# A change to a kernel

A Trainium2 kernel in raw Bass. Each change is traced through the code before it is run; then its result is given, and at the end why.

## The inputs

From the reference program:

~~~python
D_MODEL = 1024
BATCH = 1
SEQ = 256
DEPTH = 2
GRID_W = 64
CTX_LEN = 256
HEAD_DIM = 64
Q_BLOCK = 128
ROPE_THETA = 10000.0
EPS = 1e-6
M_INIT = -1e30
M_HEADS = 4
M_HEAD_DIM = 128
M_WIDTH = M_HEADS * M_HEAD_DIM
M_CHUNK = 128
CONV_K = 3
G_HEADS = 8
G_KV_HEADS = 2
W_HEADS = 8
W_KV_HEADS = 2
WINDOW = 128
N_HEADS = 8
NB_ROWS = 8
NB_COLS = 16
N_BRANCH = 4
BRANCH_WIDTH = 512
N_EXPERTS = 32
N_GROUPS = 4
EXPERTS_PER_GROUP = N_EXPERTS // N_GROUPS
TOP_K = 2
D_EXPERT = 512
MOE_BLOCK = 128
PROJ_WIDTHS = (M_WIDTH, M_WIDTH, M_WIDTH, M_WIDTH, 4 * M_HEADS,
               G_HEADS * HEAD_DIM, G_KV_HEADS * HEAD_DIM, G_KV_HEADS * HEAD_DIM,
               W_HEADS * HEAD_DIM, W_KV_HEADS * HEAD_DIM, W_KV_HEADS * HEAD_DIM,
               N_HEADS * HEAD_DIM, N_HEADS * HEAD_DIM, N_HEADS * HEAD_DIM,
               N_BRANCH * D_MODEL)
N_PROJ = sum(PROJ_WIDTHS)
kernel_name = 'hybrid_mlstm_gqa_swa_natten_moe_dit_block'
_drawn_inputs = setup_inputs
def setup_inputs(seed: int = 0) -> dict:
    key = jax.random.key(seed)
    ks = jax.random.split(key, 32)
    f32 = jnp.float32
    L, D = DEPTH, D_MODEL
    def nrm(k, shape, scale):
        return jax.random.normal(k, shape, f32) * scale
    gate_base = jnp.array([-1.0, 3.0], f32).reshape(1, 1, 2, 1)
    return {
        'x': nrm(ks[0], (BATCH, SEQ, D), 1.0),
        'c': nrm(ks[1], (BATCH, D), 1.0),
        'ctx': nrm(ks[2], (BATCH, CTX_LEN, D), 1.0),
        'c_ctx': nrm(ks[3], (D,), 1.0),
        'w_mod': nrm(ks[4], (L, D, 6 * D), 0.5 * D ** -0.5),
        'b_mod': nrm(ks[5], (L, 6 * D), 0.02),
        'norm1_g': 1.0 + nrm(ks[6], (L, D), 0.05),
        'norm2_g': 1.0 + nrm(ks[7], (L, D), 0.05),
        'w_in': nrm(ks[8], (L, D, N_PROJ), D ** -0.5),
        'm_conv_w': nrm(ks[9], (L, CONV_K, 2 * M_WIDTH), CONV_K ** -0.5),
        'm_conv_b': nrm(ks[10], (L, 2 * M_WIDTH), 0.02),
        'm_gate_b': gate_base + nrm(ks[11], (L, 2, 2, M_HEADS), 0.2),
        'm_norm_g': 1.0 + nrm(ks[12], (L, M_WIDTH), 0.05),
        'g_qnorm': 1.0 + nrm(ks[13], (L, HEAD_DIM), 0.05),
        'g_knorm': 1.0 + nrm(ks[14], (L, HEAD_DIM), 0.05),
        'w_sink': nrm(ks[15], (L, W_HEADS), 0.5),
        'n_rel_bias': nrm(ks[16], (L, N_HEADS, 2 * NB_ROWS - 1, 2 * NB_COLS - 1), 0.5),
        'w_branch': nrm(ks[17], (L, N_BRANCH, BRANCH_WIDTH, D), BRANCH_WIDTH ** -0.5),
        'w_out': nrm(ks[18], (L, D, D), D ** -0.5),
        'w_router': nrm(ks[19], (D, N_EXPERTS), D ** -0.5),
        'router_bias': nrm(ks[20], (N_EXPERTS,), 0.01),
        'e_gate': nrm(ks[21], (L, N_EXPERTS, D, D_EXPERT), D ** -0.5),
        'e_up': nrm(ks[22], (L, N_EXPERTS, D, D_EXPERT), D ** -0.5),
        'e_down': nrm(ks[23], (L, N_EXPERTS, D_EXPERT, D), D_EXPERT ** -0.5),
        'final_g': 1.0 + nrm(ks[24], (D,), 0.05),
    }
def setup_inputs(seed=0):
    import zlib
    import numpy as np
    out = dict(_drawn_inputs(seed))
    spreads = {}
    factors = {'m_conv_b': 12.215,
     'g_qnorm': 3.029,
     'g_knorm': 2.696,
     'w_sink': 30.399,
     'n_rel_bias': 3.141}
    for name, (base, spread) in spreads.items():
        noise = np.random.default_rng([zlib.crc32(name.encode()), seed]).standard_normal(out[name].shape)
        drawn = base * np.exp(spread * noise) if base else spread * noise
        out[name] = __import__('jax').numpy.asarray(drawn.astype(out[name].dtype))
    for name, factor in factors.items():
        out[name] = (out[name] * factor).astype(out[name].dtype)
    return out
~~~

## The kernel

This version passes the check below. Parts that the changes do not touch are left out, as marked.

~~~python
from contextlib import ExitStack
import numpy as np
import concourse.bass as bass
from concourse import mybir
F32 = mybir.dt.float32
I32 = mybir.dt.int32
U32 = mybir.dt.uint32
ALU = mybir.AluOpType
ACT = mybir.ActivationFunctionType
AX = mybir.AxisListType
P = 128
D = 1024
SEQ = 256
CTX = 256
TOK = SEQ + CTX
L = 2
GRID_W = 64
HD = 64
MD = 128
MH = 4
KT_D = D // P
EXPERTS = 32
GROUPS = 4
PER_GROUP = EXPERTS // GROUPS
DE = 512
EPS = 1e-6
NEG = -1e30
# ... lines 28 to 34 stand in the diff
REL_H = 2 * NB_ROWS - 1
WIDTHS = (("mq", 512), ("mk", 512), ("mv", 512), ("mo", 512), ("mif", 16), ("gq", 512), ("gk", 128), ("gv", 128),
          ("wq", 512), ("wk", 128), ("wv", 128), ("nq", 512), ("nk", 512), ("nv", 512), ("gate", 4096))
COL = {}
_at = 0
for _n, _w in WIDTHS:
    COL[_n] = _at
    _at += _w
N_PROJ = _at
CAP = (96, 64)
TILED = (False, True)
N_PAR = 16 * (4 + L * 8)
EMPTY = 1 << 20
N_TOK = (TOK, SEQ)
N_BLK = tuple(-(-N_TOK[l] // CAP[l]) for l in range(L))
CONST_COLS = {}
_at = 0
for _n, _w in (("ident", P), ("from_here", P), ("up_to_here", P), ("before", P), ("ones", P), ("fwd", 3 * P),
               ("bwd", 3 * P), ("colmask", GRID_W), ("cos", 64), ("sin", 64), ("expert", EXPERTS),
               ("falling", EXPERTS), ("gfalling", GROUPS)):
    CONST_COLS[_n] = (_at, _at + _w)
    _at += _w
N_CONST = _at
def shape_constants():
    c = np.zeros((P, N_CONST), np.float32)
    def put(name, value):
        a, b = CONST_COLS[name]
        c[:, a:b] = value
    p = np.arange(P)[:, None]
    f = np.arange(P)[None, :]
    put("ident", p == f)
    put("from_here", f >= p)
    put("up_to_here", f <= p)
    put("before", p < f)
    put("ones", 1.0)
    zero, full = np.zeros((P, P)), np.full((P, P), NEG)
    put("fwd", np.concatenate([zero, np.where(f <= p, 0.0, NEG), full], 1))
# ... lines 72 to 97 left out
def rows(l):
    return P if l < L - 1 else HALF
# ... lines 100 to 186 left out
def hybrid_moe_kernel(nc, ins, out):
# ... lines 188 to 190 left out
    with ctx:
# ... lines 192 to 197 left out
        HT = sb("HT", [P, KT_D, TOK])
# ... lines 199 to 227 left out
        OT_A = ext[:, 10240:12288].rearrange("p (j n) -> p j n", j=4)
        OT_B = br(6144, 2048).rearrange("p (j n) -> p j n", j=4)
        OT = {"A": OT_A, "D": OT_B, "B": OT_A, "C": OT_B}
# ... lines 231 to 239 left out
        SET = {"A": S0, "D": S1, "B": S0, "C": S1}
        QT, KT, V = S0["QT"], S0["KT"], S0["V"]
        O = br(6144, 2048).rearrange("p (t n) -> p t n", t=4)
        WK = 8192
        CBS = br(WK, 2048).rearrange("p (b d n) -> p b d n", b=2, d=2)
        DW = scr[:, 0:2048].rearrange("p (b d n) -> p b d n", b=2, d=2)
        A_P = scr[:, 2048:3072].rearrange("p (b n) -> p b n", b=2)
        A_PT = scr[:, 3072:4096].rearrange("p (b n) -> p b n", b=2)
        A_TMP = DW[:, 0, 0, :]
        PB = br(WK, 1024).rearrange("p (b n) -> p b n", b=2)
        PTP = br(WK + 1024, 1024).rearrange("p (b n) -> p b n", b=2)
        EB = br(WK + 2048, 1536).rearrange("p (h n) -> p h n", h=4)
# ... lines 252 to 257 left out
        CS = {"mod_a": br(2048, 1024).rearrange("p (k m) -> p k m", k=KT_D)}
# ... lines 259 to 262 left out
        XE = br(6144, 2048).rearrange("p (b n) -> p b n", b=2)
        YS = br(8192, 2048).rearrange("p (b n) -> p b n", b=2)
# ... lines 265 to 273 left out
        OVA = HT[:, :, :].rearrange("p k n -> p (k n)")
        OVB = scr[:, 0:4096]
        YG = OVA.rearrange("p (b n) -> p b n", b=4)
# ... lines 277 to 302 left out
        low = [ctx.enter_context(nc.psum_tensor(f"bank{i}", [P, 512], F32)) for i in range(4)]
        SP_ = ctx.enter_context(nc.psum_tensor("score_banks", [P, 2, 512], F32))
        PT_ = ctx.enter_context(nc.psum_tensor("turned_banks", [P, 2, 512], F32))
        ps = low + [SP_[:, i, :] for i in range(2)] + [PT_[:, i, :] for i in range(2)]
# ... lines 307 to 318 left out
        dense_free = [sem(f"dense_free{i}") for i in range(N_DENSE)]
# ... lines 320 to 355 left out
        o_full = sem("o_full")
        o_done = sem("o_done")
# ... lines 358 to 365 left out
        pair_done = sem("pair_done")
# ... lines 367 to 435 left out
        for l in range(L):
# ... lines 437 to 445 left out
            def add_block(key, src, width, stage, n, slot=None, l=l):
                if slot is None:
                    slot = sum(1 for k in BLOCK if k[0] == l) % (2 if key[1] in LATE else N_SLOT)
                parts = src if isinstance(src, list) else [(slice(0, P), src)]
# ... lines 450 to 463 left out
            def add_value(b):
                wb = ins["w_branch"][l, BRANCHES.index(b)]
                if b in "AD":
                    src = wb.rearrange("(k p) n -> p k n", p=P)
                else:
                    src = [(slice(s_ * HALF, s_ * HALF + HALF), wb[s_ * 256:s_ * 256 + 256, :].rearrange("(j c) n -> c j n", j=4))
                           for s_ in range(2)]
                add_block((l, "val" + b), src, D, "val" + b, 8)
# ... lines 472 to 482 left out
            for b in "BC":
                for j in range(len(sum_blocks(l, b))):
                    m, n = sum_blocks(l, b)[j]
                    first, last = sum_span(l, b, j)
                    for hf in range(2):
                        half_used[hf] += 1
                        HALF_BLOCK[l, b, j, hf] = 16 * half_used[hf]
                        src = ins["w_mod"][m][hf * 512:hf * 512 + 512, n * 512:n * 512 + 512].rearrange("(k p) n -> p k n", p=P)
                        free_at, wait = half_user[hf]
                        todo.append((free_at, len(todo), half_view(hf), src, wait, half_full[hf]))
# ... lines 493 to 532 left out
        def dense_wait(eng, g):
            eng.wait_ge(dense_full, g + 1)
            return ps[g % N_DENSE]
        block = ctx.enter_context(nc.Block())
        @block.sync
        def _(sp):
            sp.dma_start(craw[:, 0, :], ins["c"]).then_inc(c_loaded, 16)
            sp.dma_start(craw[:, 1, :], ins["c_ctx"]).then_inc(c_loaded, 16)
            for l in range(L):
                for at, (dst, src, wait, arrived) in enumerate(blocks[l]):
                    if wait:
                        sp.wait_ge(*wait)
                    sp.dma_start(dst, src).then_inc(arrived, 16)
                    if (l, at) == (0, 1):
                        sp.dma_start(X[0:HALF, :, :], ins["x"][0].rearrange("(t p) d -> p t d", p=HALF)).then_inc(x_loaded, 16)
                        sp.dma_start(X[HALF:P, :, :], ins["ctx"][0].rearrange("(t p) d -> p t d", p=HALF)).then_inc(x_loaded, 16)
                def load_expert(c, e, par):
                    if isinstance(e, int):
                        src = ins[("e_gate", "e_up", "e_down")[c]][l, e:e + 1]
                    else:
                        src = ins[("e_gate", "e_up", "e_down")[c]][l, bass.ds(e, 1)]
                    src = src.rearrange("a (p k) n -> p (a k) n" if c < 2 else "a (k p) n -> p (a k) n", p=P)
                    sp.dma_start(slot_view(3 * par + c, 512 if c < 2 else D), src).then_inc(w_full[3 * par + c], 16)
# ... lines 556 to 596 left out
            rows_out = out[0].rearrange("(t p) d -> p t d", p=HALF)
            for u in range(2):
                sp.wait_ge(fin_ready, u + 1)
                for h in range(2):
                    t = 2 * h + u
                    sp.dma_start(rows_out[:, t:t + 1, :], HTOK[h * HALF:h * HALF + HALF, u:u + 1, :]).then_inc(out_stored, 16)
            sp.wait_ge(out_stored, 64)
        @block.gpsimd
        def _(pool):
# ... lines 606 to 609 left out
            def par(dst, src):
                pool.dma_start(dst, src).then_inc(par_loaded, 16)
# ... lines 612 to 640 left out
            for l in range(L):
                PN = rows(l)
# ... lines 643 to 645 left out
                for hh in range(2):
                    if hh:
                        pool.wait_ge(bias_used, l + 1)
                    for half in range(2):
                        for h in range(4):
                            off = ((l * 8 + hh * 4 + h) * REL_H + (4 + 1 - half)) * REL_W + NB_COLS - GRID_W
                            src = bass.AP(rel.tensor, rel.offset + off, [[1, GRID_W], [REL_W, 6], [1, GRID_W]])
                            dst = EB[half * HALF:half * HALF + HALF, h, :].rearrange("p (r c) -> p r c", r=6)
                            pool.dma_start(dst, src).then_inc(bias_loaded, 16)
# ... lines 655 to 657 left out
                def store_row(b, j):
# ... lines 659 to 661 left out
                    for s_ in range(2):
                        pool.dma_start(mod_dram[m][s_:s_ + 1, n * 512:n * 512 + 512],
                                       ROW[s_ * HALF:s_ * HALF + 1, :]).then_inc(row_stored, 16)
# ... lines 665 to 670 left out
                for s_ in range(2 if l < L - 1 else 1):
                    rows_ = slice(s_ * HALF, s_ * HALF + HALF)
                    pool.dma_start(MODB[rows_, :], mod_dram[l][s_, 2 * D:5 * D].partition_broadcast(HALF)).then_inc(mod_loaded, 16)
                    if l < L - 1:
                        pool.dma_start(GA2[rows_, :], mod_dram[l][s_, 5 * D:6 * D].partition_broadcast(HALF)).then_inc(mod_loaded, 16)
# ... lines 676 to 732 left out
                def fetch_outputs(rows_):
                    if l < L - 1:
                        for t in range(4):
                            for k in range(2):
                                at = dest_i[:, l, 4 * k + t:4 * k + t + 1].bitcast(U32)
                                dst = (XE, YS)[k][:, t, :] if t < 2 else YG[:, 2 * (t - 2) + k, :]
                                pool.indirect_dma_start(dst, None, rows_, bass.IndirectOffsetOnAxis(at, 0)).then_inc(yg_full[t], 16)
# ... lines 740 to 746 left out
                with pool.If(most > cap):
# ... lines 748 to 753 left out
                    with pool.Fori(1, N_BLK[l]) as b:
                        with pool.Fori(0, EXPERTS) as e:
                            have = pool.value_load(cnt_i[0:1, l, bass.ds(e, 1)], min_val=0, max_val=TOK)
                            with pool.If(have > b * cap):
# ... lines 758 to 766 left out
                                for c, w in enumerate(("e_gate", "e_up", "e_down")):
                                    if c == 2:
                                        wait_alone(pool, (ov_g, n + 1))
                                    dst = (OVA, OVB, OVA)[c].rearrange("p (k n) -> p k n", k=8 if c < 2 else 4)
                                    order = "a (p k) n -> p (a k) n" if c < 2 else "a (k p) n -> p (a k) n"
                                    src = ins[w][l, bass.ds(e, 1)].rearrange(order, p=P)
                                    pool.dma_start(dst, src).then_inc(ov_w[c], 16)
# ... lines 774 to 785 left out
        def _(act):
# ... lines 787 to 789 left out
            def evac(g, dst, src, func=ACT.Copy, scale=1.0):
                bank = dense_wait(act, g)
                act.activation(dst, src(bank), func, scale=scale).then_inc(dense_free[g % N_DENSE], 1)
# ... lines 793 to 799 left out
            for l in range(L):
                PN = rows(l)
# ... lines 802 to 817 left out
                for t in range(4):
                    for hf in range(2):
                        dst = HT[:, 4 * hf:4 * hf + 4, :].rearrange("p k (s t c) -> p k s t c", s=2, t=4)[:, :, :, t, :]
                        evac(G[l, "ht", 2 * t + hf], dst,
# ... lines 822 to 836 left out
                def pt_evac(a, w):
                    act.wait_ge(pt_full, a + 1)
                    dst = A_PT[:, a % 2, :]
                    if a >= 2:
                        act.wait_ge(o_full, a - 1)
                    act.activation(dst[:, 0:w], ps[6 + a % 2][:, 0:w], ACT.Copy).then_inc(pt_ready[a % 2], 1)
                for t in range(qt):
                    evac(G[l, "mo", t], SGO[:, t, :], lambda b: b[:, :], ACT.Tanh, scale=0.5)
                def spread_evac(h):
                    if h >= 2:
                        act.wait_ge(cb_used, MH * l + h - 1)
                    for d in range(2):
                        g = G[l, "cb", 2 * h + d]
                        evac(g, CBS[:, h % 2, d, :], lambda b: b[:, :])
                        act.wait_ge(dense_free[g % N_DENSE], (g // N_DENSE + 1))
                    act.sem_inc(cb_ready, 1)
                def out_transposed(b):
                    for t in range(qt):
                        evac(G[l, "ot" + b, t], OT[b][:, :, t * P:t * P + P],
# ... lines 856 to 904 left out
                def attention(b, sqrt_at=None):
                    c0, todo = ITEMS[l, b]
                    n = len(todo)
                    def turned_copy(i):
# ... lines 909 to 913 left out
                        act.activation(PTP[:, :, 0:w], PT_[:, :, 0:w], ACT.Copy).then_inc(pair_pt, 1)
# ... lines 915 to 952 left out
                def scored(t):
                    g = G[l, "router", t]
                    bank = dense_wait(act, g)
                    act.activation(RTR[0:PN, 32 * t:32 * t + 32], bank[0:PN, 0:32], ACT.Sigmoid).then_inc(dense_free[g % N_DENSE], 1)
                    act.wait_ge(dense_free[g % N_DENSE], g // N_DENSE + 1)
# ... lines 958 to 975 left out
                def gated(n):
                    act.wait_ge(g_full, n)
                    act.wait_ge(hid_ready, n)
                    act.activation(SE[:, 0:hw], ps[2][:, 0:hw], ACT.Silu).then_inc(sg_ready, 1)
# ... lines 980 to 982 left out
                with act.If(most > cap):
                    with act.Fori(1, N_BLK[l]) as b:
                        with act.Fori(0, EXPERTS) as e:
                            have = act.value_load(cnt_i[0:1, l, bass.ds(e, 1)], min_val=0, max_val=TOK)
                            with act.If(have > b * cap):
                                n = act.snap(n_ov, min_val=0, max_val=4096)
                                act.wait_ge(ov_g, n + 1)
                                act.activation(SE[:, 0:hw], ps[2][:, 0:hw], ACT.Silu).then_inc(ov_sg, 1)
# ... lines 991 to 997 left out
        def _(pe):
            emitted = [0]
            def dense(g, mms):
                assert g == emitted[0], (g, emitted)
                emitted[0] += 1
                if g >= N_DENSE:
                    pe.wait_ge(dense_free[g % N_DENSE], g // N_DENSE)
                bank = ps[g % N_DENSE]
# ... lines 1006 to 1025 left out
            for l in range(L):
                PN = rows(l)
                qt = q_tiles(l)
                NQ = qt * P
                def modulation_sum(b, j):
                    pe.wait_ge(acc_ready, sum_index(l, b, j) + 1)
                    both = l < L - 1
                    def mms(bank):
                        for s in range(2):
                            at = s * HALF if both else 0
                            m = pe.matmul(bank[at:at + HALF, :], ones[:, 0:HALF], ACC[:, s, :],
# ... lines 1037 to 1067 left out
                def evacuated(last):
                    for g in range(last - N_DENSE + 1, last + 1):
                        pe.wait_ge(dense_free[g % N_DENSE], g // N_DENSE + 1)
# ... lines 1071 to 1113 left out
                def value(b, ft):
# ... lines 1115 to 1119 left out
                    def mms(bank):
                        for k in range(4):
                            m = pe.matmul(bank[:, 0:NQ], wb[:, k, ft * P:ft * P + P], OT[b][:, k, 0:NQ],
# ... lines 1123 to 1127 left out
                        name, j = fill_groups(l, b)[k]
                        if name[:4] == "gate":
                            gate(b, j)
                        elif name[:3] == "val":
                            value(name[3], j)
                        elif name in ("nq", "nk"):
                            project_features(l, name, weights(pe, (l, name)), (j,), NQ if name == "nq" else TOK)
                        elif name == "nv":
                            project_tokens(l, name, weights(pe, (l, name)), (j,), 512)
                        elif name in ("gq", "wq"):
                            project_tokens(l, name, weights(pe, (l, name)), (j,), 512)
                        elif name in ("gkv", "wkv"):
                            project_tokens(l, name, weights(pe, (l, name[0] + "k")), (j,), 256)
                def pairs(b):
                    c0, todo = ITEMS[l, b]
                    n = len(todo)
                    QT_, KT_, V_, KT1, KV = (SET[b][x] for x in ("QT", "KT", "V", "KT1", "KV"))
                    def scores(i):
                        j, q = todo[i]
                        c = c0 + i
                        lo = 0 if q < 2 else 256
                        if c:
                            pe.wait_ge(pair_exp, c)
                        for hf in range(2):
                            s = hf * HD
                            k_ = KT_[s:s + HD, j, lo:512] if b == "D" else KT1[s:s + HD, lo:512]
                            m = pe.matmul(SP_[:, hf, lo:512], QT_[s:s + HD, j, q * P:q * P + P], k_, start=True, stop=True)
                        m.then_inc(pair_scored, 1)
                    def turn(i):
                        c = c0 + i
                        pe.wait_ge(pair_p, c + 1)
                        if c:
                            pe.wait_ge(pair_pt, c)
                        for hf in range(2):
                            for k in range(4 if todo[i][1] < 2 else 2):
                                m = pe.transpose(PT_[:, hf, k * P:k * P + P], PB[:, hf, k * P:k * P + P], ident)
                        m.then_inc(pair_turned, 1)
                    def values(i):
# ... lines 1166 to 1179 stand in the diff
                        if i:
                            turn(i - 1)
                        if i < n:
                            scores(i)
                        if i == n and b in "DB":
                            operands_transposed("B" if b == "D" else "C")
                        if b == "D" and i == TURN_A:
                            out_transposed("A")
                        groups = due(l, b, i)
                        half = (len(groups) + 1) // 2
                        fill(b, groups[:half])
                        for j in sums_at(l, b, i):
                            modulation_sum(b, j)
                        if i:
                            values(i - 1)
                        fill(b, groups[half:])
                def attention():
                    a0, todo = ITEMS[l, "A"]
                    n = len(todo)
                    QT_, KT_, V_ = (SET["A"][x] for x in ("QT", "KT", "V"))
                    def scores(i):
                        h, q = todo[i]
                        a = a0 + i
                        lo = 0 if q < 2 else 256
                        if a >= 2:
                            pe.wait_ge(p_ready, a - 1)
                        bank = ps[4 + a % 2]
                        cols = slice(q * P, q * P + P)
                        pe.matmul(bank[:, lo:512], QT_[:, h, cols], KT_[:, h, lo:512], start=True, stop=True).then_inc(s_full, 1)
                    def turn(i):
                        h, q = todo[i]
                        a = a0 + i
                        pe.wait_ge(p_ready, a + 1)
                        if parity_count(a, a % 2):
                            pe.wait_ge(pt_ready[a % 2], parity_count(a, a % 2))
                        src = A_P[:, a % 2, :]
                        nk = 4 if q < 2 else 2
                        for k in range(nk):
                            m = pe.transpose(ps[6 + a % 2][:, k * P:k * P + P], src[:, k * P:k * P + P], ident)
                        m.then_inc(pt_full, 1)
                    def values(i):
# ... lines 1221 to 1232 stand in the diff
                        if i < n:
                            scores(i)
                        if 1 <= i <= n:
                            turn(i - 1)
                        if 2 <= i <= n + 1:
                            values(i - 2)
                        if i < n and spread_head(l, i) is not None:
                            spread(spread_head(l, i))
                        fill("A", due(l, "A", i))
                pe.wait_ge(cc_ready, l + 1)
                spread(0)
                pe.wait_ge(act_evac, 8 * (l + 1))
                evacuated(G[l, "mv", 3])
                attention()
                evacuated(G[l, "nv", 3])
                pairs("D")
                evacuated(G[l, "ktB", 0])
                pairs("B")
                evacuated(G[l, "ktC", 0])
                pairs("C")
                for ft in range(8):
                    value("C", ft)
                pe.wait_ge(mg_done, 32 * (l + 1))
                wo = [weights(pe, (l, "out", n)) for n in range(2)]
                def out_tile(t):
                    if l < L - 1:
                        for n in range(2):
                            def mms(bank):
                                for k in range(KT_D):
                                    m = pe.matmul(bank[:, :], MG[:, k, t * P:t * P + P], wo[n][:, k, :], start=k == 0, stop=k == KT_D - 1)
                                return m
                            dense(G[l, "out", 2 * t + n], mms)
                    else:
                        def mms(bank):
                            for k in range(KT_D):
                                for n in range(2):
                                    m = pe.matmul(bank[n * HALF:n * HALF + HALF, :], MG[:, k, t * HALF:t * HALF + HALF], wo[n][:, k, :],
# ... lines 1270 to 1313 left out
                def turn_tokens(par, pn):
                    xe = XE[0:cap, par, :].rearrange("c (p k) -> c k p", k=KT_D)
                    for k in range(KT_D):
                        m = pe.transpose(ps[k // 4][:, (k % 4) * cap:(k % 4) * cap + cap], xe[:, k, :], ident[0:cap, 0:cap])
                    return m
                XTv = XT[:, 0:8 * cap].rearrange("p (k c) -> p k c", k=8)
                def hidden(bank, w):
                    if TILED[l]:
                        for k in range(KT_D):
                            for hf in range(2):
                                m = pe.matmul(ps[bank][hf * HALF:hf * HALF + cap, 0:256], XTv[:, k, :],
                                              w[:, k, hf * 256:hf * 256 + 256], start=k == 0, stop=k == KT_D - 1)
                        return m
                    for f in range(4):
                        for k in range(KT_D):
                            for hf in range(2):
                                rows_ = slice(hf * HALF, hf * HALF + HALF)
                                m = pe.matmul(ps[bank][rows_, f * cap:f * cap + cap],
                                              w[:, k, f * P + hf * HALF:f * P + hf * HALF + HALF], XTv[:, k, :],
                                              start=k == 0, stop=k == KT_D - 1)
                    return m
                def down(n, w, par):
                    hv = HID[:, par, 0:4 * cap].rearrange("p (f c) -> p f c", f=4)
                    for f in range(4):
                        m = pe.matmul(ps[4 + n][0:cap, :], hv[:, f, :], w[:, f, n * 512:n * 512 + 512],
                                      start=f == 0, stop=f == 3)
                    return m
                def down_held(w, par):
                    hv = HID[:, par, 0:4 * cap].rearrange("p (f c) -> p f c", f=4)
                    for f in range(4):
                        for hf in range(2):
                            m = pe.matmul(ps[4][hf * HALF:hf * HALF + HALF, :], hv[:, f, 0:HALF], w[:, f, hf * 512:hf * 512 + 512],
                                          start=f == 0, stop=f == 3)
                    m.then_inc(y_full, 1)
                    for f in range(4):
                        for t in range(4):
                            m = pe.matmul(ps[5][t * 32:t * 32 + 32, 0:256], hv[:, f, HALF:cap], w[:, f, t * 256:t * 256 + 256],
                                          start=f == 0, stop=f == 3)
                    m.then_inc(y_full, 1)
                def turn_hidden(par):
                    for c in range(2):
                        m = pe.transpose(ps[6][:, c * P:c * P + P], HID[:, par, c * P:c * P + P], ident)
                    return m
                def down_tiled(w):
                    for f in range(4):
                        lhs = HT2[:, f % 2, (f // 2) * HALF:(f // 2) * HALF + HALF]
                        for hf in range(2):
                            m = pe.matmul(ps[4][hf * HALF:hf * HALF + HALF, :], lhs, w[:, f, hf * 512:hf * 512 + 512],
# ... lines 1362 to 1444 left out
        def _(dve):
# ... lines 1446 to 1448 left out
            def free(g, ins_):
                ins_.then_inc(dense_free[g % N_DENSE], 1)
            def free_step(g, ins_):
                ins_.then_inc(dense_free[g % N_DENSE], 1)
                dve.wait_ge(dense_free[g % N_DENSE], g // N_DENSE + 1)
            sum_ops = [0]
            dve.wait_ge(csil_ready, 1)
            def spread_c(stage):
                for s in range(2):
                    dst = CS[stage][:, :, s * HALF:s * HALF + HALF]
                    last = dve.tensor_copy(dst, csil[:, s, :].unsqueeze(2).to_broadcast([P, KT_D, HALF]))
# ... lines 1460 to 1475 left out
            for l in range(L):
                PN = rows(l)
                qt = q_tiles(l)
                NQ = qt * P
                def modulated(dst, pn, t, scale, shift, done):
                    step(dve.scalar_tensor_tensor(out=dst[0:pn, t, :], in0=X[0:pn, t, :], scalar=rstd[0:pn, t:t + 1],
                                                  in1=scale[0:pn, :], op0=ALU.mult, op1=ALU.mult))
                    dve.tensor_tensor(dst[0:pn, t, :], dst[0:pn, t, :], shift[0:pn, :], ALU.add).then_inc(done, 1)
                def mod_arrived(n):
                    g = G[l, "mod_a", n]
                    dve.wait_ge(dense_free[g % N_DENSE], g // N_DENSE + 1)
# ... lines 1487 to 1507 left out
                for t in range(4):
                    dve.tensor_tensor(HTOK[:, t, :], HTOK[:, t, :], MODA[:, 0:D], ALU.add).then_inc(h_ready, 1)
                if l == 0:
                    dve.wait_ge(par_loaded, N_PAR)
                    step(dve.tensor_scalar(nsink[:, :, :], sink[:, :, :], -1.0, None, ALU.mult))
                for n in range(8):
                    T_ = (QT if n < 4 else KT)[:, n % 4, :]
                    segs = 2 if (n >= 4 or NQ == TOK) else 1
                    g = G[l, "mq" if n < 4 else "mk", n % 4]
                    bank = dense_wait(dve, g)
                    w3 = segs * 256
                    def seg(ap, a, b_):
                        return ap[:, 0:w3].rearrange("p (s c) -> p s c", s=segs)[:, :, a:b_]
                    if n == 0:
                        dve.wait_ge(h_ready, 4 * l + 4)
                    step(dve.tensor_scalar(T_[:, 0:w3], bank[:, 0:w3], conv_w[:, l, 1, n:n + 1], conv_b[:, l, n:n + 1],
                                           ALU.mult, ALU.add))
                    step(dve.scalar_tensor_tensor(out=seg(T_, 1, 256), in0=seg(bank, 0, 255), scalar=conv_w[:, l, 0, n:n + 1],
                                                  in1=seg(T_, 1, 256), op0=ALU.mult, op1=ALU.add))
                    free_step(g, dve.scalar_tensor_tensor(out=seg(T_, 0, 255), in0=seg(bank, 1, 256),
                                                          scalar=conv_w[:, l, 2, n:n + 1], in1=seg(T_, 0, 255),
                                                          op0=ALU.mult, op1=ALU.add))
                    dve.sem_inc(conv_ready, 1)
                for t in range(4):
                    g = G[l, "mif", t]
                    bank = dense_wait(dve, g)
                    free_step(g, dve.tensor_tensor(ifb[:, t, :], bank[:, 0:16], gate_b[:, l, :], ALU.add))
                gv = ifb[:, :, :].rearrange("p t (d g h) -> p t d g h", d=2, g=2)
                step(dve.tensor_copy(fx.rearrange("p t (d h) -> p t d h", d=2), gv[:, :, :, 1, :]))
                dve.scalar_tensor_tensor(out=fabs, in0=fx, scalar=-1.0, in1=fx, op0=ALU.mult, op1=ALU.max).then_inc(fabs_ready, 1)
                dve.wait_ge(fln_ready, l + 1)
                dve.scalar_tensor_tensor(out=lf, in0=fx, scalar=0.0, in1=fe, op0=ALU.min, op1=ALU.subtract).then_inc(lf_ready, 1)
                for t in range(4):
                    g = G[l, "cum", t]
                    bank = dense_wait(dve, g)
                    step(dve.tensor_copy(bb[:, t, :], bank[:, 0:8]))
                    free_step(g, dve.tensor_tensor(cc[:, t, :].rearrange("p (d h) -> p d h", d=2), gv[:, t, :, 0, :],
                                                   bank[:, 0:8].rearrange("p (d h) -> p d h", d=2), ALU.subtract))
# ... lines 1546 to 1552 stand in the diff
                    h, q = todo[i]
                    own = 0 if q < 2 else 256
                    if q == 0:
                        dve.wait_ge(cb_ready, MH * l + h + 1)
                    for d in range(2):
                        strip = const(("fwd", "bwd")[d])
                        at = P - (q % 2) * P
                        w_, m_ = DW[:, i % 2, d, :], mx[:, i % 2, d, :]
                        step(dve.tensor_tensor(w_[:, own:own + 256], CBS[:, h % 2, d, own:own + 256],
                                               strip[:, at:at + 256], ALU.add))
                        dve.tensor_reduce(m_[:, 0:1], w_[:, own:own + 256], AX.X, ALU.max)
                        src = CBS[:, h % 2, d, 256:512] if q < 2 else w_[:, 256:512]
                        step(dve.tensor_reduce(m_[:, 1:2], src, AX.X, ALU.max))
                        dve.tensor_reduce(m_[:, 3:4], m_[:, 0:2], AX.X, ALU.max, negate=True).then_inc(
                            mx_ready if d else dve_half, 1)
                    if q == qt - 1:
                        dve.sem_inc(cb_used, 1)
                def weigh(i):
                    h, q = todo[i]
                    a = a0 + i
                    lo = 0 if q < 2 else 256
                    dve.wait_ge(s_full, a + 1)
                    dve.wait_ge(w_ready, w_base + i + 1)
                    w_ = DW[:, i % 2, :, :]
                    for d in range(2):
                        step(dve.scalar_tensor_tensor(out=w_[:, d, lo:512], in0=ps[4 + a % 2][:, lo:512], scalar=MD ** -0.5,
                                                      in1=w_[:, d, lo:512], op0=ALU.mult, op1=ALU.mult,
                                                      accum_out=den[:, d:d + 1]))
                        step(dve.scalar_tensor_tensor(out=rden[:, d:d + 1], in0=den[:, d:d + 1], scalar=-1.0,
                                                      in1=den[:, d:d + 1], op0=ALU.mult, op1=ALU.max))
                        step(dve.tensor_tensor(den[:, d:d + 1], rden[:, d:d + 1], guard[:, i % 2, d:d + 1], ALU.max))
                        step(dve.reciprocal(rden[:, d:d + 1], den[:, d:d + 1]))
                    if a >= 2:
                        dve.wait_ge(pt_full, a - 1)
                    p_ = A_P[:, a % 2, 0:512 - lo]
                    step(dve.tensor_scalar(p_, w_[:, 0, lo:512], rden[:, 0:1], None, ALU.mult))
                    dve.scalar_tensor_tensor(out=p_, in0=w_[:, 1, lo:512], scalar=rden[:, 1:2],
                                             in1=p_, op0=ALU.mult, op1=ALU.add).then_inc(p_ready, 1)
                decay(0)
                for i in range(len(todo) + 2):
# ... lines 1593 to 1596 left out
                    if i >= 2:
                        h1, q1 = todo[i - 2]
                        o_evac(a0 + i - 2, O[:, q1, h1 * MD:(h1 + 1) * MD])
                dve.wait_ge(o_done, a0 + len(todo))
# ... lines 1601 to 1603 left out
                dve.tensor_scalar(hss[:, 0:4 * qt], hss[:, 0:4 * qt], 4.0 / MD, 4.0 * EPS, ALU.mult, ALU.add).then_inc(hss_ready, 1)
# ... lines 1605 to 1607 left out
                for g in range(g - N_DENSE + 1, g + 1):
                    dve.wait_ge(dense_free[g % N_DENSE], g // N_DENSE + 1)
                for t in range(qt):
                    for h in range(MH):
                        o_ = O[:, t, h * MD:(h + 1) * MD]
                        last = dve.scalar_tensor_tensor(out=o_, in0=o_, scalar=hrs[:, 4 * t + h:4 * t + h + 1],
                                                        in1=m_norm[:, l, h * MD:(h + 1) * MD], op0=ALU.mult, op1=ALU.mult)
# ... lines 1615 to 1624 left out
                def value(b, ft):
# ... lines 1626 to 1629 left out
                    dve.wait_ge(dense_free[gate % N_DENSE], gate // N_DENSE + 1)
# ... lines 1631 to 1663 left out
                def sum_rows(b, i):
                    for j in sums_at(l, b, i):
                        at = sum_index(l, b, j)
                        both = l < L - 1
                        pn = P if both else HALF
# ... lines 1669 to 1696 left out
                def part_evacuated(key):
                    g = G[(l,) + key]
                    dve.wait_ge(dense_free[g % N_DENSE], g // N_DENSE + 1)
# ... lines 1700 to 1743 left out
                def attention(b):
# ... lines 1745 to 1754 left out
                            step(dve.tensor_tensor(SP_[:, :, 0:256], SP_[:, :, 0:256],
                                                   strip.unsqueeze(1).to_broadcast([P, 2, 256]), ALU.add))
                        if q < 2 and b == "D":
                            if j % 2 == 0 and q == 0:
                                dve.wait_ge(bias_loaded, 128 * (2 * l + j // 2 + 1))
                                for h_ in range(4):
                                    step(dve.scalar_tensor_tensor(
                                        out=EB[:, h_, :].rearrange("p (r c) -> p r c", r=6),
                                        in0=EB[:, h_, :].rearrange("p (r c) -> p r c", r=6), scalar=8.0,
                                        in1=const("colmask").unsqueeze(1).to_broadcast([P, 6, GRID_W]),
                                        op0=ALU.mult, op1=ALU.add))
                            at = (2 - 2 * q) * GRID_W
                            rows_ = SP_[:, :, 0:256].rearrange("p h (r c) -> p h r c", r=4)
                            bias = EB[:, 2 * (j % 2):2 * (j % 2) + 2, at:at + 256].rearrange("p h (r c) -> p h r c", r=4)[:, :, :, ::-1]
                            step(dve.tensor_tensor(rows_, rows_, bias, ALU.add))
                            if j == 1 and q == 1:
                                dve.sem_inc(bias_used, 1)
                        step(dve.tensor_reduce(nm[:, cols], SP_[:, :, lo:512], AX.X, ALU.max, negate=True))
                        if b == "C":
                            step(dve.scalar_tensor_tensor(out=nms[:, cols], in0=nm[:, cols], scalar=0.125,
                                                          in1=nsink[:, l, j:j + 5:4], op0=ALU.mult, op1=ALU.min))
                            last = dve.tensor_tensor(esink[:, cols], nms[:, cols], sink[:, l, j:j + 5:4], ALU.add)
                        else:
                            last = dve.tensor_scalar(nms[:, cols], nm[:, cols], 0.125, None, ALU.mult)
                        last.then_inc(pair_peak, 1)
                    def normalise(i):
                        j, q = todo[i]
                        c = c0 + i
                        w = 512 if q < 2 else 256
                        cols = slice(2 * (c % 2), 2 * (c % 2) + 2)
                        dve.wait_ge(pair_exp, c + 1)
                        if b == "C":
                            step(dve.tensor_tensor(rsum[:, cols], rsum[:, cols], esink[:, cols], ALU.add))
                        step(dve.reciprocal(rden[:, 0:2], rsum[:, cols]))
                        for hf in range(2):
                            last = dve.tensor_scalar(PB[:, hf, 0:w], PB[:, hf, 0:w], rden[:, hf:hf + 1], None, ALU.mult)
                        last.then_inc(pair_p, 1)
                    def outputs(i):
# ... lines 1793 to 1799 stand in the diff
                            normalise(i)
                        groups = due(l, b, i)
                        half = (len(groups) + 1) // 2
                        fill(b, groups[:half])
                        sum_rows(b, i)
                        if i:
                            outputs(i - 1)
                        if b == "D":
                            prepare_normed(i)
                        if b == "B":
                            prepare_plain(i)
                        if i == n:
                            dve.wait_ge(pair_done, c0 + n)
                            dve.sem_inc(o_ready, 1)
                        fill(b, groups[half:])
                        for j in range(len(sum_blocks(l, b))):
                            first, last = sum_span(l, b, j)
                            ops, width = sum_list(l, b, j), last - first
                            part = ops[len(ops) * (i - first) // width:len(ops) * (i - first + 1) // width] if first <= i < last else []
                            if part:
                                accumulate(b, j, part)
                attention("D")
                attention("B")
                attention("C")
                for ft in range(8):
                    value("C", ft)
                dve.wait_ge(mod_loaded, 32 + 80 * l + (80 if l < L - 1 else 48))
                GA1, SH2, SC2 = (MODB[:, k * D:(k + 1) * D] for k in range(3))
                step(dve.scalar_tensor_tensor(out=SC2[0:PN, :], in0=SC2[0:PN, :], scalar=1.0, in1=G2[0:PN, :],
                                              op0=ALU.add, op1=ALU.mult))
                def residual(t):
                    for n in range(2):
                        g = G[l, "out", 2 * t + n] if l < L - 1 else G[l, "out", t]
                        bank = dense_wait(dve, g)
                        cols = slice(n * 512, n * 512 + 512)
                        src = bank[0:PN, :] if l < L - 1 else bank[n * HALF:n * HALF + HALF, :]
                        last = dve.scalar_tensor_tensor(out=TMP[0:PN, :], in0=src, scalar=0.5,
                                                        in1=GA1[0:PN, cols], op0=ALU.mult, op1=ALU.mult)
# ... lines 1838 to 1873 left out
                def first_max(dst, src, eq, falling, n):
                    step(dve.tensor_reduce(m1, src, AX.X, ALU.max))
                    step(dve.tensor_tensor(eq, src, wide(m1, n), ALU.is_equal))
                    step(dve.tensor_tensor(eq, eq, over(falling, n), ALU.mult))
                    step(dve.tensor_reduce(m2, eq, AX.X, ALU.max))
                    step(dve.tensor_tensor(dst, eq, wide(m2, n), ALU.is_equal))
# ... lines 1880 to 1920 left out
                else:
                    for h in range(2):
                        part = slice(h * HALF, h * HALF + HALF)
                        for k in range(2):
                            at = 4 * k + 2 * h
                            dve.tensor_copy(dest2[part, 2 * k:2 * k + 2], dest_i[0:HALF, l, at:at + 2])
                            last = dve.tensor_copy(wn2[part, k, :], wn[0:HALF, l, k, 2 * h:2 * h + 2])
                    step(last)
                    step(dve.tensor_copy(X[HALF:P, 0:2, :], X[0:HALF, 2:4, :]))
# ... lines 1930 to 1933 left out
                def take_tokens(xt_done):
                    for hf in range(2):
                        last = dve.tensor_copy(XT[:, hf * hw:hf * hw + hw], ps[hf][:, 0:hw])
                    last.then_inc(xt_done, 1)
                def take_outputs(par, done):
                    for hf in range(2):
                        src = ps[4][hf * HALF:hf * HALF + HALF, :] if TILED[l] else ps[4 + hf][0:cap, :]
                        last = dve.tensor_copy(YS[0:cap, par, hf * 512:hf * 512 + 512], src)
# ... lines 1942 to 1945 left out
                def expert(i, j, next_too):
# ... lines 1947 to 1949 left out
                    dve.tensor_tensor(HID[:, j, 0:hw], SE[:, 0:hw], ps[3][:, 0:hw], ALU.mult).then_inc(hid_ready, 1)
# ... lines 1951 to 1955 left out
                    for hf in range(2):
                        dve.tensor_copy(YS[0:HALF, j, hf * 512:hf * 512 + 512], ps[4][hf * HALF:hf * HALF + HALF, :])
                    dve.wait_ge(y_full, 2 * n)
                    for t in range(4):
                        last = dve.tensor_copy(YS[HALF:cap, j, t * 256:t * 256 + 256], ps[5][t * 32:t * 32 + 32, 0:256])
                    last.then_inc(y_done, 1)
                def take_hidden(done):
                    dve.tensor_copy(HT2[:, :, :], ps[6][:, 0:2 * P].rearrange("p (c n) -> p c n", c=2)).then_inc(done, 1)
                def multiply(n, j):
                    dve.wait_ge(sg_ready, n)
                    dve.wait_ge(u_full, n)
                    dve.tensor_tensor(HID[:, j, 0:256], SE[:, 0:256], ps[3][:, 0:256], ALU.mult).then_inc(hid_ready, 1)
# ... lines 1968 to 2000 left out
                with dve.If(most > cap):
                    with dve.Fori(1, N_BLK[l]) as b:
                        with dve.Fori(0, EXPERTS) as e:
                            have = dve.value_load(cnt_i[0:1, l, bass.ds(e, 1)], min_val=0, max_val=TOK)
                            with dve.If(have > b * cap):
# ... lines 2006 to 2010 left out
                                dve.tensor_tensor(HID[:, 0, 0:hw], SE[:, 0:hw], ps[3][:, 0:hw], ALU.mult).then_inc(ov_hid, 1)
# ... lines 2012 to 2059 left out
~~~

## The check

Each version is built for the chip and then run in the instruction-level simulator with its race detector on. The run must end, and the outputs must be finite and agree with the reference within bounds. A version can fail by a data race, a semaphore race, a deadlock, NaN or inf, wrong values, a read of memory that it has not written, or a refusal by the build. The simulator fills memory that was never written with NaN and refuses most reads of bytes that still belong to an earlier tile. The race detector takes semaphore waits and drains, with what follows from them, as order. Queue order serves between TensorE's matmuls and transposes, except in the row-tile case below; on another engine it does not order a compute instruction's write after an earlier compute instruction's read, whatever the distance. It also counts as data races, when nothing orders them, two engines on one PSUM bank and 32-partition quadrant, reads included; two matmuls from different row tiles of one tiling mode into one bank and quadrant; and two Pool instructions in which different Q7 cores both read or both write the same 16 partitions, the cores being counted from each operand's start partition. A wait on an engine's compute instruction covers its earlier compute instructions. Most reads of SBUF or PSUM bytes last written under another tensor's name are refused, padding included.

## Change 1, to the kernel above

~~~diff
--- before.py
+++ after.py
@@ -28,7 +28,7 @@
 RING = 6
 N_SLOT = 3
 SLOT = 4096
-N_DENSE = 2
+N_DENSE = 3
 HALF = 64
 NB_ROWS, NB_COLS = 8, 16
 REL_W = 2 * NB_COLS - 1
@@ -1166,14 +1166,14 @@
                         j, q = todo[i]
                         c = c0 + i
                         pe.wait_ge(pair_pt, c + 1)
-                        if c >= 2:
-                            pe.wait_ge(pair_done, c - 1)
+                        if c:
+                            pe.wait_ge(pair_done, c)
                         tiles = range(4) if q < 2 else (2, 3)
                         for n_, s in enumerate(tiles):
                             for hf in range(2):
                                 at = j * P + hf * HD if b == "D" else P + hf * HD
                                 v = (V_ if b == "D" else KV)[:, s, at:at + HD]
-                                m = pe.matmul(ps[2 + c % 2][hf * HALF:hf * HALF + HALF, 0:P], v, PTP[:, hf, n_ * P:n_ * P + P],
+                                m = pe.matmul(ps[3][hf * HALF:hf * HALF + HALF, 0:P], v, PTP[:, hf, n_ * P:n_ * P + P],
                                               start=n_ == 0, stop=n_ == len(tiles) - 1)
                         m.then_inc(pair_out, 1)
                     for i in range(n + 1):
@@ -1221,12 +1221,12 @@
                         h, q = todo[i]
                         a = a0 + i
                         pe.wait_ge(pt_ready[a % 2], parity_count(a, a % 2) + 1)
-                        if a >= 2:
-                            pe.wait_ge(o_done, a - 1)
+                        if a:
+                            pe.wait_ge(o_done, a)
                         src = A_PT[:, a % 2, :]
                         tiles = range(4) if q < 2 else (2, 3)
                         for n_, s in enumerate(tiles):
-                            m = pe.matmul(ps[2 + a % 2][:, 0:MD], src[:, n_ * P:n_ * P + P], V_[:, s, h * MD:(h + 1) * MD],
+                            m = pe.matmul(ps[3][:, 0:MD], src[:, n_ * P:n_ * P + P], V_[:, s, h * MD:(h + 1) * MD],
                                           start=n_ == 0, stop=n_ == len(tiles) - 1)
                         m.then_inc(o_full, 1)
                     for i in range(stage_steps(l, "A")):
@@ -1546,7 +1546,7 @@
                 dve.sem_inc(cc_ready, 1)
                 def o_evac(a, dst):
                     dve.wait_ge(o_full, a + 1)
-                    dve.tensor_copy(dst, ps[2 + a % 2][:, 0:MD]).then_inc(o_done, 1)
+                    dve.tensor_copy(dst, ps[3][:, 0:MD]).then_inc(o_done, 1)
                 a0, todo = ITEMS[l, "A"]
                 w_base = sum(len(ITEMS[m, "A"][1]) for m in range(l))
                 def decay(i):
@@ -1793,7 +1793,7 @@
                         j, q = todo[i]
                         c = c0 + i
                         dve.wait_ge(pair_out, c + 1)
-                        dve.tensor_copy(OT[b][:, j, q * P:q * P + P], ps[2 + c % 2][:, 0:P]).then_inc(pair_done, 1)
+                        dve.tensor_copy(OT[b][:, j, q * P:q * P + P], ps[3][:, 0:P]).then_inc(pair_done, 1)
                     for i in range(n + 1):
                         if i < n:
                             peaks(i)
~~~

### Trace

1. Hunks in diff order.
- `N_DENSE = 2` becomes `3`: the dense ring covers ps[0..2], and there are three `dense_free` semaphores. Every `g % N_DENSE` and `g // N_DENSE` changes.
- PE pair `values`: target `ps[2 + c % 2]` becomes `ps[3]`. The wait goes from `pair_done >= c-1` for c>=2 to `pair_done >= c` for c>=1.
- PE branch A `values`: target becomes `ps[3]`, and the wait becomes `o_done >= a` for a>=1.
- DVE `o_evac`: source becomes `ps[3][:, 0:MD]`.
- DVE pair `outputs`: source becomes `ps[3][:, 0:P]`.

2. Ring arithmetic. `dense(g)` waits `dense_free[g % 3] >= g // 3` when g >= 3.
- g=0,1,2 take banks 0,1,2 with no wait.
- g=3 waits `dense_free[0] >= 1`, which is the release of g=0. g=4 waits `dense_free[1] >= 1`, and g=8 waits `dense_free[2] >= 2` (g=2 and g=5).
- In general the wait asks for the release of g-3, the bank's previous user.
- Consumers use `eng.wait_ge(dense_full, g + 1)` and `ps[g % N_DENSE]`, the same bank. Releases go to `dense_free[g % N_DENSE]` in `evac`, `free`, `free_step` and `scored`.
- The list `[sem(...) for i in range(N_DENSE)]` grows with the constant. One more semaphore is small against the 256 on the core, of which some are reserved, although the full list is not printed.

3. Can ACT and DVE increments on one `dense_free` meet a wait in either order? Take g released by ACT and g+3 by DVE. PE emits g+3 only after `dense_free[g%3] >= g//3 + 1 - 0`, evaluated for g+3 as `(g+3)//3`, which counts g's release. DVE sees g+3 only through `dense_full`, incremented afterwards. The increments on each semaphore are therefore a chain, and each value has one meaning.

4. Do partial waits still cover what two banks covered? With two banks, emission of g implied release of g-2. With three it implies only g-3.
- `evacuated(last)` loops `range(last - N_DENSE + 1, last + 1)`, so it waits for last-2, last-1 and last. Those three counts cover all earlier groups through the chains.
- The DVE loop `for g in range(g - N_DENSE + 1, g + 1)` widens likewise. Python evaluates the range once, before rebinding g.
- `mod_arrived`, `part_evacuated`, `spread_evac` and the gate wait in `value` each name one g, with the general formula. The release is attached to the evacuating instruction, and the check states that a wait on an engine's compute instruction covers its earlier compute instructions.
- The buffers behind `gate` and `value` are in omitted lines. For an alternation gate k = g, value k = g+1, gate k+1 = g+2, value k+1 = g+3, gate k+2 = g+4, the last waits for g+1, so value k has finished. A two-deep gate buffer in that pattern remains ordered. The real depth cannot be read, so some risk stays.

5. Branch A on a single bank. Does `o_done >= a` protect ps[3]? At a=0 there is no wait and no earlier output. At a=1 `o_done >= 1` means `o_evac(0)` completed. At a=5 it is `o_done >= 5`, evacuations 0 to 4. `o_evac` waits `o_full >= a+1`, and PE cannot issue item a+1 until `o_done` reaches a+1. Read and write alternate strictly, so there is no bank collision and no overwritten result.

6. Does this tighter handshake close a cycle in A? PE step i runs `scores(i)`, `turn(i-1)`, `values(i-2)`. For local indices with a0=0, `values(i-2)` needs `o_evac(i-3)`, which DVE does at the tail of its step i-1.
- Step i=3: `values(1)` needs `o_evac(0)` from DVE step 2. `o_evac(0)` needs `values(0)`, which PE did in step 2.
- PE has already passed `turn(2)`, whose `p_ready >= 3` required DVE `weigh(2)`. The lines placing `weigh` and `decay` in the loop are left out. If `weigh(i)` sits in DVE step i before the tail, `weigh(2)` is in step 2 and `o_evac(0)` comes in that same step's tail. If `weigh` sits one step later, `o_evac(0)` preceded it.
- `decay(i+1)` for a new head waits `cb_ready`, fed by `spread`, which follows `values` in PE's step. It could matter only if that decay stood between `weigh(i)` and the tail and the spread came in PE's next step. The printed lines do not show such an arrangement.
- Last PE step that runs `values`, i=n+1: `values(n-1)` needs `o_evac(n-2)` in DVE step n, which exists because DVE runs `range(len(todo) + 2)`.
- ACT `pt_evac(a)` waits `o_full >= a-1`, item a-2. At PE step i, ACT is at most owed `pt_evac(i-1)`, needing `values(i-3)` from the previous PE step. `values(i-2)` needs only `pt_evac(i-2)`. No cycle appears.

7. Pairs on one bank. PE step i runs `turn(i-1)`, `scores(i)`, fills, sums, `values(i-1)`. `values(i-1)` with c=c0+i-1 waits `pair_done >= c`, so `outputs(i-2)` is done.
- Step 1: `values(0)` at c=0 has no wait.
- Step 2: `values(1)` needs `pair_done >= 1`, from `outputs(0)` in DVE step 1. Before it, DVE step 1 needs `scores(1)`, the exp of item 1, `fill(groups[:half])` and `sum_rows(1)`. PE supplied these in step 1, or in the first half of the fill before `values(0)`. `outputs(0)` then needs `values(0)`, also step 1.
- A middle step i=6: `values(5)` needs `outputs(4)` from DVE step 5, all fed by PE step 5. PE's own `turn(5)` had already required `normalise(5)` from DVE step 5.
- Last step i=n: `values(n-1)` needs `outputs(n-2)`, DVE step n-1. DVE step n then does `outputs(n-1)`. No cycle.
- Branch changes: the first item of B waits `pair_done >= c0`, every D output, already produced in DVE's step n. The same holds for C and for layer 1.

8. Handover of ps[3] from A to D. In layer 0, c=0 carries no wait, while `o_evac` of A's last item reads ps[3]. Can they overlap? `values(0)` of D waits `pair_pt`, which follows `pair_turned`, then `pair_p` from DVE `normalise(0)`. DVE reaches that only after `dve.wait_ge(o_done, a0 + len(todo))`. Ordered. In layer 1, A's first item waits `o_done >= a0`, long met. The previous bank 3 reader there is the expert phase's DVE multiply, and DVE's later layer 1 work feeds `p_ready`, which PE `turn` waits for before any `values`.

9. Bank 2 is the new sharing: dense ring against the expert `ps[2]` gate product, read by `act.activation(SE[:, 0:hw], ps[2][:, 0:hw], ACT.Silu)`.
- Entering the experts: tokens reach XE only through destinations computed from the router groups. Those depend on the released `out` groups, so the dense readers of bank 2 up to the `out` groups precede the first gate matmul by data. The exact PE wait on XE is in omitted lines.
- Leaving them: the last Silu increments `sg_ready`, DVE waits for it and increments `hid_ready`, and the down product needs that HID before PE finishes the layer. PE's next dense write to bank 2 is later in its queue, so the ACT read is ordered before it. The overflow path has the same shape with `ov_sg` and `ov_hid`.
- Omitted lines could hold another direct use of ps[2] beside dense work. None is printed.

10. Matmul details. The pair `values` writes column halves `hf * HALF` of bank 3 with 128-row operands, so no second row tile enters the bank. Its `start` clears only its own two quadrants, as the Trainium skill's PSUM page gives the zero region per bank and quadrant. Dense groups never choose bank 3, since g % 3 is at most 2. The copies read fp32 PSUM on VectorE, which is legal.

11. Weighing. No fault follows from the printed lines. The riskiest new access is the write into the single bank 3 directly after its last read, closed by `pe.wait_ge(pair_done, c)` and `pe.wait_ge(o_done, a)`. Second is bank 2 between experts and dense, closed by `hid_ready` after `sg_ready`. Residual risk lies in omitted buffers that might lean on a two-deep ring. The forecast is that the version passes.

Verdict before the run: it passes the check (chance of passing: 80 in 100).

### Result

The version passed the check. It also gave the right result on a Trainium2 chip.

## Why change 1 passed

A near version failed with a data race:

~~~text
PsumBankConflict: PSUM bank conflict (core 0): PE WRITE(bank3) and the earlier DVE READ(bank3) both use PSUM bank 3, partitions 0-31, and nothing orders them: the earlier instruction is DVE instruction #117 and engine PE is only synchronized with DVE instructions through #116.
Prior Instruction I-8716 : DVE TensorCopy wait:S[o_full]>=1 out=[dt.float32@scr_set+10240:[[15872, 128], [1, 128]]] in=[dt.float32@bank3_set:[[512, 128], [1, 128]]]  update:S[o_done]++1
[cut]
~~~

From that version to this one:

~~~diff
--- before.py
+++ after.py
@@ -1167,6 +1167,6 @@
                         c = c0 + i
                         pe.wait_ge(pair_pt, c + 1)
-                        if c >= 2:
-                            pe.wait_ge(pair_done, c - 1)
+                        if c:
+                            pe.wait_ge(pair_done, c)
                         tiles = range(4) if q < 2 else (2, 3)
                         for n_, s in enumerate(tiles):
@@ -1174,5 +1174,5 @@
                                 at = j * P + hf * HD if b == "D" else P + hf * HD
                                 v = (V_ if b == "D" else KV)[:, s, at:at + HD]
-                                m = pe.matmul(ps[3][hf * HALF:hf * HALF + HALF, c % 2 * P:c % 2 * P + P], v, PTP[:, hf, n_ * P:n_ * P + P],
+                                m = pe.matmul(ps[3][hf * HALF:hf * HALF + HALF, 0:P], v, PTP[:, hf, n_ * P:n_ * P + P],
                                               start=n_ == 0, stop=n_ == len(tiles) - 1)
                         m.then_inc(pair_out, 1)
@@ -1222,10 +1222,10 @@
                         a = a0 + i
                         pe.wait_ge(pt_ready[a % 2], parity_count(a, a % 2) + 1)
-                        if a >= 2:
-                            pe.wait_ge(o_done, a - 1)
+                        if a:
+                            pe.wait_ge(o_done, a)
                         src = A_PT[:, a % 2, :]
                         tiles = range(4) if q < 2 else (2, 3)
                         for n_, s in enumerate(tiles):
-                            m = pe.matmul(ps[3][:, a % 2 * MD:a % 2 * MD + MD], src[:, n_ * P:n_ * P + P], V_[:, s, h * MD:(h + 1) * MD],
+                            m = pe.matmul(ps[3][:, 0:MD], src[:, n_ * P:n_ * P + P], V_[:, s, h * MD:(h + 1) * MD],
                                           start=n_ == 0, stop=n_ == len(tiles) - 1)
                         m.then_inc(o_full, 1)
@@ -1547,5 +1547,5 @@
                 def o_evac(a, dst):
                     dve.wait_ge(o_full, a + 1)
-                    dve.tensor_copy(dst, ps[3][:, a % 2 * MD:a % 2 * MD + MD]).then_inc(o_done, 1)
+                    dve.tensor_copy(dst, ps[3][:, 0:MD]).then_inc(o_done, 1)
                 a0, todo = ITEMS[l, "A"]
                 w_base = sum(len(ITEMS[m, "A"][1]) for m in range(l))
@@ -1794,5 +1794,5 @@
                         c = c0 + i
                         dve.wait_ge(pair_out, c + 1)
-                        dve.tensor_copy(OT[b][:, j, q * P:q * P + P], ps[3][:, c % 2 * P:c % 2 * P + P]).then_inc(pair_done, 1)
+                        dve.tensor_copy(OT[b][:, j, q * P:q * P + P], ps[3][:, 0:P]).then_inc(pair_done, 1)
                     for i in range(n + 1):
                         if i < n:
~~~

The place most likely to break is bank 3. Every attention output now lands there, and DVE copies it out while PE is about to write the next item. Branch A is held by `pe.wait_ge(o_done, a)`, since `o_evac(a-1)` brings `o_done` to a. The pairs are held the same way by `pe.wait_ge(pair_done, c)`.

The near version kept `if a >= 2: pe.wait_ge(o_done, a - 1)` and alternated column halves, `a % 2 * MD`, inside bank 3. That wait covers only the evacuation of item a-2, so the copy of item a-1 could still be reading. Its message names a DVE TensorCopy with `wait:S[o_full]>=1`, which is `o_evac(0)`. PE is synchronized through DVE instruction #116, and the copy is #117. The PE write is likely that of item 1, which in the near version had no `o_done` wait; the message does not name it.

The deciding rule is that two engines on one PSUM bank and quadrant must be ordered even on disjoint columns. The check states it, the message applies it, and the Trainium skill's PSUM page measures it as `PSUM_COLLISION`. In the original kernel the parity banks `ps[2 + a % 2]` made the looser wait sufficient.

The tighter handshake closes no cycle: the run ended.

The trace in hindsight. The forecast was right. Step 5 decided it, with step 7 for the pairs.

Step 3's formula, "`dense_free[g%3] >= g//3 + 1 - 0`, evaluated for g+3 as `(g+3)//3`", is right, since both sides give the same count. Step 4's "With two banks, emission of g implied release of g-2. With three it implies only g-3" is right too.

Step 10 is false where it says the pair `values` "writes column halves `hf * HALF` of bank 3": `ps[3][hf * HALF:hf * HALF + HALF, 0:P]` takes partition halves of the bank, which are different column tiles of the array. Its conclusion that no second row tile enters the bank stands.

Steps 4, 6 and 9 rested on left-out lines: the gate buffer depth, the placing of `weigh` and `decay`, and PE's expert waits. The pass settles these doubts for the simulator, and the correct chip run agrees. Step 9's chain from `sg_ready` through `hid_ready` stands in printed DVE lines; the PE wait on `hid_ready` does not.

To carry over. When double-buffered PSUM outputs are folded into one bank, check that the writer waits for the immediately preceding evacuation; separate columns of one bank do not replace that wait. Then walk the tighter handshake for a cycle.
